# Loop order of the matmuls in the tensor engine's general 1024-deep projection unit

A Trainium2 kernel in raw Bass, reviewed for correctness before it was run.

## The reference

~~~python
import math
import jax, jax.numpy as jnp
from jax import lax
import numpy as np
D_MODEL = 1024
BATCH = 1
SEQ = 1024
DEPTH = 2
DEC_BATCH = 8
DEC_SEQ = 4
PAST_LEN = 256
PAGE_SIZE = 128
N_A_LAYERS = DEPTH // 2
N_B_LAYERS = DEPTH - N_A_LAYERS
D_RNN = D_MODEL
N_RG_BLOCKS = 8
RG_BLOCK = D_RNN // N_RG_BLOCKS
RG_CONV_W = 4
RG_C = 8.0
HEAD_DIM = 64
N_HEADS = D_MODEL // (2 * HEAD_DIM)
D_K = N_HEADS * 2 * HEAD_DIM
D_V = N_HEADS * 2 * HEAD_DIM
ATTN_SCALE = HEAD_DIM ** -0.5
D_FF = 3 * D_MODEL
FFN_CONV_W = 3
N_BUCKETS = 32
MAX_DISTANCE = 128
Q_BLOCK = 128
EPS = 1e-6
NEG_INF = -1e30
kernel_name = 'yoco_rglru_diffattn_step'
def rmsnorm(x, g):
    xf = x.astype(jnp.float32)
    xf = xf * lax.rsqrt(jnp.mean(xf * xf, axis=-1, keepdims=True) + EPS)
    return (xf * g.astype(jnp.float32)).astype(x.dtype)
def causal_dwconv(x_full, w, b):
    width = w.shape[0]
    t_len = x_full.shape[1] - width + 1
    out = b
    for j in range(width):
        out = out + x_full[:, j:j + t_len] * w[j]
    return out
def block_diag(x, w, b):
    bsz, t_len, _ = x.shape
    xb = x.reshape(bsz, t_len, N_RG_BLOCKS, RG_BLOCK)
    return jnp.einsum('btnc,ncd->btnd', xb, w).reshape(bsz, t_len, D_RNN) + b
def rglru_mixer(x, h0, conv_buf, positions, w_in, conv_w, conv_b, w_a, b_a, w_x, b_x, lam, w_out):
    u = x @ w_in
    gate_branch, rec = u[..., :D_RNN], u[..., D_RNN:]
    x_full = jnp.concatenate([conv_buf.astype(rec.dtype), rec], axis=1)
    xc = causal_dwconv(x_full, conv_w, conv_b)
    new_buf = x_full[:, -(RG_CONV_W - 1):]
    r = jax.nn.sigmoid(block_diag(xc, w_a, b_a).astype(jnp.float32))
    i = jax.nn.sigmoid(block_diag(xc, w_x, b_x).astype(jnp.float32))
    log_a = -RG_C * r * jax.nn.softplus(-lam.astype(jnp.float32))
    reset = (positions == 0)[None, :, None]
    a = jnp.where(reset, 0.0, jnp.exp(log_a))
    mult = jnp.where(reset, 1.0, jnp.sqrt(-jnp.expm1(2.0 * log_a)))
    bterm = mult * i * xc.astype(jnp.float32)
    bterm = bterm.at[:, 0].add(a[:, 0] * h0.astype(jnp.float32))
    def combine(left, right):
        return (left[0] * right[0], right[0] * left[1] + right[1])
    _, h = lax.associative_scan(combine, (a, bterm), axis=1)
    y = (h.astype(x.dtype) * jax.nn.gelu(gate_branch)) @ w_out
    return y, h[:, -1].astype(x.dtype), new_buf
def conv_ffn(x, buf, w_up, conv_w, conv_b, w_down):
    u = x @ w_up
    u_full = jnp.concatenate([buf.astype(u.dtype), u], axis=1)
    uc = causal_dwconv(u_full, conv_w, conv_b)
    new_buf = u_full[:, -(FFN_CONV_W - 1):]
    val, gate = uc[..., :D_FF], uc[..., D_FF:]
    return (jax.nn.gelu(gate) * val) @ w_down, new_buf
def rel_bucket(rel):
    n = jnp.maximum(rel, 0)
    max_exact = N_BUCKETS // 2
    nf = jnp.maximum(n, 1).astype(jnp.float32)
    large = max_exact + (jnp.log(nf / max_exact) / math.log(MAX_DISTANCE / max_exact)
                         * (N_BUCKETS - max_exact)).astype(jnp.int32)
    large = jnp.minimum(large, N_BUCKETS - 1)
    return jnp.where(n < max_exact, n, large)
def diff_attn_core(q, q_pos, segments, rel_bias, lam):
    scores = []
    for k, v, k_pos in segments:
        s = jnp.einsum('bqhcd,bkhcd->bhcqk', q, k).astype(jnp.float32) * ATTN_SCALE
        rel = q_pos[:, None] - k_pos[None, :]
        bias = jnp.transpose(jnp.take(rel_bias, rel_bucket(rel), axis=0), (2, 0, 1)).astype(jnp.float32)
        s = jnp.where((rel >= 0)[None, None, None], s + bias[None, :, None], NEG_INF)
        scores.append(s)
    p = jax.nn.softmax(jnp.concatenate(scores, axis=-1), axis=-1)
    w = p[:, :, 0] - lam * p[:, :, 1]
    out = 0.0
    off = 0
    for k, v, k_pos in segments:
        n = k.shape[1]
        out = out + jnp.einsum('bhqk,bkhe->bqhe', w[..., off:off + n].astype(v.dtype), v)
        off += n
    return out
def diff_attn_layer(x, positions, segments, w_q, lq1, lk1, lq2, lk2, subln, w_o, rel_bias, layer_idx):
    bsz, t_len, _ = x.shape
    q = (x @ w_q).reshape(bsz, t_len, N_HEADS, 2, HEAD_DIM)
    lam_init = 0.8 - 0.6 * math.exp(-0.3 * layer_idx)
    lam = (jnp.exp(jnp.sum(lq1.astype(jnp.float32) * lk1.astype(jnp.float32)))
           - jnp.exp(jnp.sum(lq2.astype(jnp.float32) * lk2.astype(jnp.float32))) + lam_init)
    if t_len % Q_BLOCK == 0:
        nb = t_len // Q_BLOCK
        qb = jnp.moveaxis(q.reshape(bsz, nb, Q_BLOCK, N_HEADS, 2, HEAD_DIM), 1, 0)
        pb = positions.reshape(nb, Q_BLOCK)
        o = lax.map(lambda qp: diff_attn_core(qp[0], qp[1], segments, rel_bias, lam), (qb, pb))
        o = jnp.moveaxis(o, 0, 1).reshape(bsz, t_len, N_HEADS, 2 * HEAD_DIM)
    else:
        o = diff_attn_core(q, positions, segments, rel_bias, lam)
    o = rmsnorm(o, subln) * (1.0 - lam_init)
    return o.reshape(bsz, t_len, D_V) @ w_o
def shared_kv(x, kv_norm, w_kv):
    bsz, t_len, _ = x.shape
    kv = rmsnorm(x, kv_norm) @ w_kv
    k = kv[..., :D_K].reshape(bsz, t_len, N_HEADS, 2, HEAD_DIM)
    v = kv[..., D_K:].reshape(bsz, t_len, N_HEADS, 2 * HEAD_DIM)
    return k, v
def run_trunk(x, pos0, rg_h0, rg_buf0, ffn_buf0, past, p):
    t_len = x.shape[1]
    positions = pos0 + jnp.arange(t_len, dtype=jnp.int32)
    new_h, new_rbuf, new_fbuf = [], [], []
    segments = None
    k_new = None
    v_new = None
    for l in range(DEPTH):
        xn = rmsnorm(x, p['norm_mix'][l])
        if l < N_A_LAYERS:
            y, h_last, rbuf = rglru_mixer(xn, rg_h0[l], rg_buf0[l], positions,
                                          p['rg_w_in'][l], p['rg_conv_w'][l], p['rg_conv_b'][l],
                                          p['rg_w_a'][l], p['rg_b_a'][l], p['rg_w_x'][l], p['rg_b_x'][l],
                                          p['rg_lambda'][l], p['rg_w_out'][l])
            new_h.append(h_last)
            new_rbuf.append(rbuf)
        else:
            if l == N_A_LAYERS:
                k_new, v_new = shared_kv(x, p['kv_norm'], p['w_kv'])
                segments = [(k_new, v_new, positions)]
                if past is not None:
                    pk, pv = past
                    segments = [(pk, pv, jnp.arange(pk.shape[1], dtype=jnp.int32))] + segments
            j = l - N_A_LAYERS
            y = diff_attn_layer(xn, positions, segments, p['attn_w_q'][j], p['lam_q1'][j], p['lam_k1'][j],
                                p['lam_q2'][j], p['lam_k2'][j], p['attn_subln'][j], p['attn_w_o'][j],
                                p['rel_bias'], l)
        x = x + y
        y, fbuf = conv_ffn(rmsnorm(x, p['norm_ffn'][l]), ffn_buf0[l], p['ffn_w_up'][l],
                           p['ffn_conv_w'][l], p['ffn_conv_b'][l], p['ffn_w_down'][l])
        new_fbuf.append(fbuf)
        x = x + y
    return (rmsnorm(x, p['final_norm']), jnp.stack(new_h), jnp.stack(new_rbuf),
            jnp.stack(new_fbuf), k_new, v_new)
def setup_inputs(seed: int = 0) -> dict:
    key = jax.random.key(seed)
    ks = iter(jax.random.split(key, 48))
    f32 = jnp.float32
    def nrm(shape, scale):
        return jax.random.normal(next(ks), shape, f32) * scale
    n_pages = PAST_LEN // PAGE_SIZE
    used = DEC_BATCH * n_pages
    n_pool = used + max(1, used // 4)
    page_table = jax.random.permutation(next(ks), n_pool)[:used].reshape(DEC_BATCH, n_pages).astype(jnp.int32)
    u_lam = jax.random.uniform(next(ks), (N_A_LAYERS, D_RNN), f32, 0.9, 0.999)
    return {
        'x_prompt': nrm((BATCH, SEQ, D_MODEL), 1.0),
        'x_sample': nrm((DEC_BATCH, DEC_SEQ, D_MODEL), 1.0),
        'state_rglru_h': nrm((N_A_LAYERS, DEC_BATCH, D_RNN), 0.5),
        'state_rglru_conv': nrm((N_A_LAYERS, DEC_BATCH, RG_CONV_W - 1, D_RNN), 0.5),
        'state_ffn_conv': nrm((DEPTH, DEC_BATCH, FFN_CONV_W - 1, 2 * D_FF), 0.5),
        'cache_k': nrm((n_pool, PAGE_SIZE, N_HEADS, 2, HEAD_DIM), 1.0),
        'cache_v': nrm((n_pool, PAGE_SIZE, N_HEADS, 2 * HEAD_DIM), 1.0),
        'page_table': page_table,
        'rel_bias': nrm((N_BUCKETS, N_HEADS), 0.3),
        'norm_mix': 1.0 + nrm((DEPTH, D_MODEL), 0.02),
        'norm_ffn': 1.0 + nrm((DEPTH, D_MODEL), 0.02),
        'final_norm': 1.0 + nrm((D_MODEL,), 0.02),
        'rg_w_in': nrm((N_A_LAYERS, D_MODEL, 2 * D_RNN), D_MODEL ** -0.5),
        'rg_conv_w': nrm((N_A_LAYERS, RG_CONV_W, D_RNN), RG_CONV_W ** -0.5),
        'rg_conv_b': nrm((N_A_LAYERS, D_RNN), 0.02),
        'rg_w_a': nrm((N_A_LAYERS, N_RG_BLOCKS, RG_BLOCK, RG_BLOCK), RG_BLOCK ** -0.5),
        'rg_b_a': nrm((N_A_LAYERS, D_RNN), 0.1),
        'rg_w_x': nrm((N_A_LAYERS, N_RG_BLOCKS, RG_BLOCK, RG_BLOCK), RG_BLOCK ** -0.5),
        'rg_b_x': nrm((N_A_LAYERS, D_RNN), 0.1),
        'rg_lambda': jnp.log(u_lam / (1.0 - u_lam)),
        'rg_w_out': nrm((N_A_LAYERS, D_RNN, D_MODEL), D_RNN ** -0.5),
        'kv_norm': 1.0 + nrm((D_MODEL,), 0.02),
        'w_kv': nrm((D_MODEL, D_K + D_V), D_MODEL ** -0.5),
        'attn_w_q': nrm((N_B_LAYERS, D_MODEL, D_K), D_MODEL ** -0.5),
        'lam_q1': nrm((N_B_LAYERS, HEAD_DIM), 0.1),
        'lam_k1': nrm((N_B_LAYERS, HEAD_DIM), 0.1),
        'lam_q2': nrm((N_B_LAYERS, HEAD_DIM), 0.1),
        'lam_k2': nrm((N_B_LAYERS, HEAD_DIM), 0.1),
        'attn_subln': 1.0 + nrm((N_B_LAYERS, 2 * HEAD_DIM), 0.02),
        'attn_w_o': nrm((N_B_LAYERS, D_V, D_MODEL), D_V ** -0.5),
        'ffn_w_up': nrm((DEPTH, D_MODEL, 2 * D_FF), D_MODEL ** -0.5),
        'ffn_conv_w': nrm((DEPTH, FFN_CONV_W, 2 * D_FF), FFN_CONV_W ** -0.5),
        'ffn_conv_b': nrm((DEPTH, 2 * D_FF), 0.02),
        'ffn_w_down': nrm((DEPTH, D_FF, D_MODEL), D_FF ** -0.5),
    }
def reference(x_prompt, x_sample, state_rglru_h, state_rglru_conv, state_ffn_conv, cache_k, cache_v,
              page_table, rel_bias, norm_mix, norm_ffn, final_norm, rg_w_in, rg_conv_w, rg_conv_b,
              rg_w_a, rg_b_a, rg_w_x, rg_b_x, rg_lambda, rg_w_out, kv_norm, w_kv, attn_w_q,
              lam_q1, lam_k1, lam_q2, lam_k2, attn_subln, attn_w_o, ffn_w_up, ffn_conv_w,
              ffn_conv_b, ffn_w_down):
    p = {'rel_bias': rel_bias, 'norm_mix': norm_mix, 'norm_ffn': norm_ffn, 'final_norm': final_norm,
         'rg_w_in': rg_w_in, 'rg_conv_w': rg_conv_w, 'rg_conv_b': rg_conv_b, 'rg_w_a': rg_w_a,
         'rg_b_a': rg_b_a, 'rg_w_x': rg_w_x, 'rg_b_x': rg_b_x, 'rg_lambda': rg_lambda,
         'rg_w_out': rg_w_out, 'kv_norm': kv_norm, 'w_kv': w_kv, 'attn_w_q': attn_w_q,
         'lam_q1': lam_q1, 'lam_k1': lam_k1, 'lam_q2': lam_q2, 'lam_k2': lam_k2,
         'attn_subln': attn_subln, 'attn_w_o': attn_w_o, 'ffn_w_up': ffn_w_up,
         'ffn_conv_w': ffn_conv_w, 'ffn_conv_b': ffn_conv_b, 'ffn_w_down': ffn_w_down}
    dt = x_prompt.dtype
    bp = x_prompt.shape[0]
    yp, hp, rbp, fbp, kp, vp = run_trunk(
        x_prompt, 0,
        jnp.zeros((N_A_LAYERS, bp, D_RNN), dt),
        jnp.zeros((N_A_LAYERS, bp, RG_CONV_W - 1, D_RNN), dt),
        jnp.zeros((DEPTH, bp, FFN_CONV_W - 1, 2 * D_FF), dt),
        None, p)
    bs = x_sample.shape[0]
    past_len = page_table.shape[1] * cache_k.shape[1]
    past_k = jnp.take(cache_k, page_table, axis=0).reshape(bs, past_len, N_HEADS, 2, HEAD_DIM)
    past_v = jnp.take(cache_v, page_table, axis=0).reshape(bs, past_len, N_HEADS, 2 * HEAD_DIM)
    ys, hs, rbs, fbs, ks, vs = run_trunk(x_sample, past_len, state_rglru_h, state_rglru_conv,
                                         state_ffn_conv, (past_k, past_v), p)
    return (yp, ys, hp, rbp, fbp, kp, vp, hs, rbs, fbs, ks, vs)
_drawn_inputs = setup_inputs
def setup_inputs(seed=0):
    import zlib
    import numpy as np
    out = dict(_drawn_inputs(seed))
    spreads = {}
    factors = {'final_norm': 2.89, 'kv_norm': 2.723, 'lam_q1': 5.692, 'lam_k1': 8.0, 'attn_subln': 5.468}
    for name, (base, spread) in spreads.items():
        noise = np.random.default_rng([zlib.crc32(name.encode()), seed]).standard_normal(out[name].shape)
        drawn = base * np.exp(spread * noise) if base else spread * noise
        out[name] = __import__('jax').numpy.asarray(drawn.astype(out[name].dtype))
    for name, factor in factors.items():
        out[name] = (out[name] * factor).astype(out[name].dtype)
    return out
~~~

## The kernel before

This version passed the check below.

Parts that the change does not touch are left out, as marked.

~~~python
from contextlib import ExitStack
import numpy as np
import concourse.bass as bass
from concourse import mybir
P = 128
D = 1024
KT = D // P
SEQ = 1024
NB, NS = 8, 4
TS = NB * NS
T = SEQ + TS
NCH = 3
CH = T // NCH
PAST = 256
PAGE = 128
NPG = PAST // PAGE
NPOOL = 20
NH = 8
HD = 64
DFF = 3072
FT = DFF // P
GROUPS = FT // 2
RW = 4
FW = 3
EPS = 1e-6
NEG = -1e30
BUCKETS, MAXDIST = 32, 128
LAM_INIT = 0.8 - 0.6 * float(np.exp(-0.3))
U_RG = 0
U_OUT = U_RG + 2 * KT
U_F0 = U_OUT + KT
F_UNITS = 6 * GROUPS
U_A = U_F0 + F_UNITS
U_O = U_A + 3 * NH
U_F1 = U_O + KT
NU = U_F1 + F_UNITS
A_RG = 0
A_OUT = A_RG + 4 * KT
A_F0 = A_OUT + KT
F_ACCS = 12 * GROUPS
A_A = A_F0 + F_ACCS
A_O = A_A + 2
# ... lines 43 to 74 left out
AFTER = accs_after()
assert len(AFTER) == NU
C_GMIX0, C_GFFN0, C_GKV, C_GMIX1, C_GFFN1, C_GOUT = (8 * i for i in range(6))
C_RGW = 48
C_RGB = C_RGW + RW * KT
C_BA = C_RGB + KT
C_BX = C_BA + KT
C_LAM = C_BX + KT
C_SUB = C_LAM + KT
C_FW = C_SUB + 1
NFC = (FW + 1) * 2 * FT
NCOL = C_FW + 2 * NFC
REL0 = SEQ - 1
LINE = SEQ + P
SG = 4
QUARTERS = 4
QT = SEQ // QUARTERS
SBB = NB // SG
NKEY = PAST + NS
SCOLS = TS + PAST
TILES = (0, 1, 7, 6, 2, 3, 5, 4)
STEPS = NH * 8
LEAD = 24
FIRST = 28
RATE = 9
PRODUCTS = (3 * NH - 2) * NCH * KT
# ... lines 101 to 145 left out
EV = {e: n for n, e in enumerate(ring_order())}
BANK, TURN = places()
FINAL = 5 * KT
FLO = (0, 400, 800)
FW_ = (400, 400, 256)
def final_cols(c):
    return slice(FLO[c], FLO[c] + FW_[c])
def root_cols(c):
    return slice(FLO[c] // QUARTERS, (FLO[c] + FW_[c]) // QUARTERS)
def final_piece(n):
    return ((0, 1, 0, 1, 2)[n // KT], n % KT)
def final_index(c, o):
    return (2 + c) * KT + o
def program(nc, I, O, S):
    F32, F32R, I32 = mybir.dt.float32, mybir.dt.float32r, mybir.dt.int32
    ALU, ACT = mybir.AluOpType, mybir.ActivationFunctionType
    X_AXIS = mybir.AxisListType.X
    with ExitStack() as ctx:
# ... lines 164 to 172 left out
        X = sb("x", [P, KT, T])
        a0 = top[0]
        Y = sb("y", [P, KT, T])
        n0 = top[0]
        XNH = sb("xn_hi", [P, KT, T], F32R)
        XNL = sb("xn_lo", [P, KT, T], F32R)
        n1 = top[0]
        w0 = top[0]
        WRAW = sb("w_raw", [P, 2, KT, P])
        WHI = sb("w_hi", [P, 2, KT, P], F32R)
        WLO = sb("w_lo", [P, 2, KT, P], F32R)
        w1 = top[0]
        COL = sb("columns", [P, NCOL])
        ONES = sb("ones", [P, P])
        IDENT = sb("ident", [P, P])
        PICK = sb("first_rows", [P, P])
        EPSC = sb("eps", [P, 1])
        CARRY = sb("carriers", [P, 11])
        HBA = sb("half_b_a", [P, KT])
        HBX = sb("half_b_x", [P, KT])
        SP2 = sb("softplus_twice", [P, KT])
        SPM = sb("softplus_minus_4", [P, KT])
        SPT = sb("softplus_tmp", [P, 4, KT])
        NLAM = sb("neg_lambda", [P, 4])
        SUBG = sb("subln_scaled", [P, 1])
        CROW = sb("sample_row_factor", [P, 1])
        T8 = sb("tmp8", [P, NB])
        RST = sb("rg_conv_state", [P, KT, NB, RW - 1])
        H0 = sb("rg_h_state", [P, KT, NB])
        RTAIL = sb("rg_conv_tails", [P, KT, NB + 1, RW - 1])
        HTAIL = sb("rg_h_tails", [P, KT, NB + 1])
        r0 = top[0]
        RINV = sb("inverse_rms", [P, T])
        l0 = top[0]
        LINEW = 1088
        Z = [sb(f"line{i}", [P, LINEW]) for i in range(7)]
# ... lines 209 to 211 left out
        XCH = sb("xc_hi", [P, T], F32R)
        XCL = sb("xc_lo", [P, T], F32R)
        c1 = top[0]
        QP = sb("q_padded", [P, 272])
        f0 = top[0]
        FST = sb("ffn_state", [P, 2 * FT, NB, FW - 1])
        FTAIL = sb("ffn_tails", [P, 2 * FT, NB + 1, FW - 1])
        g0 = top[0]
        GRAW = sb("gate_w_raw", [P, 2, 2, P])
        GHI = sb("gate_w_hi", [P, 2, 2, P], F32R)
        GLO = sb("gate_w_lo", [P, 2, 2, P], F32R)
        LAMV = at("lam_vectors", [P, 4, HD], F32, a0)
        LAMP = at("lam_products", [P, 2, HD], F32, a0 + 1024)
        TAB = at("bias_table", [BUCKETS + 1, NH], F32, a0 + 2048)
        HOT = at("one_hot", [BUCKETS + 1, LINE], F32, a0 + 4096)
        BLN = at("bias_line", [NH, LINE], F32, a0 + 4096 + 4 * LINE)
        CONVT = at("conv_tmp", [P, LINEW], F32,
                   n0 - 4 * LINEW)
        HHI = at("h_hi", [P, 4, T], F32R, a0)
        HLO = at("h_lo", [P, 4, T], F32R, a0 + 16 * T)
# ... lines 232 to 239 left out
        PICKS = at("first_rows_apart", [P, QUARTERS, P], F32, l0 + 4 * 4 * LINEW)
# ... lines 241 to 245 left out
        RT = at("roots_by_third", [P, CH], F32, l0 + 5 * 4 * LINEW)
        RQ = at("roots_by_quarter", [P, QT + TS], F32, l0 + 3 * 4 * LINEW)
        QHI, QLO, KHI, KLO = ([] for _ in range(4))
# ... lines 249 to 252 left out
        KC = xr("k_pages", [P, NB * NPG, PAGE])
        VC = xr("v_pages", [P, NB * NPG, P])
        KS = xr("k_sample", [P, TS])
        RAW = [yr(f"raw{p}", [P, T]) for p in range(2)]
        V = [yr(f"v{p}", [P, KT, P]) for p in range(2)]
        VS = yr("v_sample", [P, P])
        PR0 = [zr(f"probs0_{p}", [P, 512 + 512 * (p // 2)]) for p in range(4)]
        PR1 = [zr(f"probs1_{p}", [P, SEQ]) for p in range(2)]
        PR = (PR0, PR1)
        WTS = [zr(f"w_t{p}", [P, SEQ]) for p in range(2)]
        JUNK = zr("square_out", [P, P])
        OTB = [zr("o_t_head0", [P, 512]), cr("o_t_head1", [P, 512])]
        SPR = cr("sample_probs", [P, SCOLS])
        BIAS = cr("bias_strip", [P, 2, SEQ])
        SBI = cr("sample_bias", [P, SCOLS + NS])
        PT = cr("pages", [1, NB * NPG], I32)
        SMK = cr("sample_mask", [P, TS + 2])
        OQ = fr("o_q", [P, 2, 8, P])
        OSM = fr("o_sample", [P, NH, TS])
        OSQ = fr("o_sample_sq", [P, NH, TS])
        SW = fr("sample_w_t", [P, NPG, TS])
        SWN = fr("sample_w_new_t", [P, TS])
        SOUT = fr("sample_out", [P, SBB, P])
        SC1 = fr("sample_c1", [P, NPG, TS])
        SCN = fr("sample_c1_new", [TS, TS])
        MX = fr("minima", [P, 4, 2])
        SSUM = fr("sums", [P, 2, 2, 8])
        SQS = fr("square_sums", [P, 2, 8])
        SM = fr("small", [P, 4, 8])
        SST = fr("sample_stats", [P, 8])
        PS = ctx.enter_context(nc.psum_tensor("psum", [P, 8, 512], F32))
        def sem(name):
            return ctx.enter_context(nc.semaphore(name))
# ... lines 286 to 288 left out
        g_hi, g_lo = sem("g_hi"), sem("g_lo")
        acc_done = sem("acc_done")
        acc_free = [sem("acc_free0"), sem("acc_free1")]
        sq_done, sum_done, sum_mm, root_done = (
# ... lines 293 to 306 left out
        FS = [{n: sem(f"{n}{i}") for n in ("u_state", "u_used", "tap_done", "vc_ready", "gc_ready", "gg_ready",
# ... lines 308 to 340 left out
        def col(c, n=None):
            return COL[:, c:c + 1] if n is None else COL[:, bass.ds(n + c, 1)]
        XCS = (Z[0], XC1)
        def taps_line(n):
            return CONVT if n else Z[6]
        def as_acc(line):
            return line.rearrange("p (c t) -> p c t", c=NCH)
        def acc(a):
            s = a % 2
            return PS[:, 3 * s:3 * s + 3, 0:CH]
        def tile(region, k, i=None, m=1):
            if i is None:
                return region[:, k, :]
            return region[:, bass.ds(i * m + k, 1), :].rearrange("p a t -> p (a t)")
# ... lines 355 to 357 left out
        def val(base, i=None, m=0):
            return base if i is None else i * m + base
        def wait_acc(eng, a, i=None, m=0):
            eng.wait_ge(acc_done, val(a + 1, i, m))
        def wait_read(eng, a, i=None, m=0):
            eng.wait_ge(acc_free[a % 2], val(a // 2 + 1, i, m // 2))
# ... lines 364 to 392 left out
        def _(sp):
# ... lines 394 to 483 left out
            for h in range(NH - 2):
                sp.wait_ge(o_out, 32 * (h + 1))
                sp.dma_start(XNL[:, h, 0:SEQ].bitcast(F32), S["o"][:, h, :]).then_inc(o_back[h], 16)
            wait_event(sp, "output", NH - 1)
            sp.wait_ge(s_done, 16 * (NH - 1))
            sp.wait_ge(x_out, 16)
            sp.dma_start(X[:, :, :], S["x"]).then_inc(x_back, 16)
            pairs(U_O + 2, NU)
            for c, lo in ((c, lo) for c in range(NCH) for lo in range(0, KT, 2)):
                hi = lo + 2
                cols = final_cols(c)
                sp.wait_ge(yt_done, KT * c + hi)
                sp.dma_start(O["y"][:, lo:hi, cols], X[:, lo:hi, cols]).then_inc(y_out, 16)
            sp.wait_ge(y_out, 16 * NCH * KT // 2)
            sp.wait_ge(rg_out, 32)
            for s in range(2):
# ... lines 500 to 502 left out
        def _(pool):
# ... lines 504 to 509 left out
            def split(u, used, i=None, m=0, stride=0):
                s = u % 2
                if used:
                    pool.wait_ge(acc_done, val(used, i, stride))
                pool.wait_ge(w_in[s], val(16 * (u // 2 + 1), i, 8 * m))
                pool.tensor_scalar(WHI[:, s], WRAW[:, s], 1.0, 0.0, ALU.mult, ALU.add
                                   ).then_inc(w_hi, 1)
                pool.wait_ge(w_hi, val(u + 1, i, m))
                pool.tensor_tensor(WLO[:, s], WRAW[:, s], WHI[:, s].bitcast(F32), ALU.subtract
                                   ).then_inc(w_lo, 1)
            def straight(lo, hi):
# ... lines 521 to 535 left out
            def first_high():
                pool.wait_ge(w_in[0], 16)
                pool.tensor_scalar(WHI[:, 0], WRAW[:, 0], 1.0, 0.0, ALU.mult, ALU.add
                                   ).then_inc(w_hi, 1)
            def gates(n):
                if n >= 2:
                    pool.wait_ge(acc_done, acc_diag(n - 2) + 2)
                pool.wait_ge(g_in[n % 2], 16 * (n // 2 + 1))
                pool.tensor_scalar(GHI[:, n % 2], GRAW[:, n % 2], 1.0, 0.0, ALU.mult, ALU.add
# ... lines 545 to 560 left out
            def split_scaled(n):
                u = U_A + n
                s = u % 2
                if n < 4:
                    pool.wait_ge(acc_done, AFTER[u - 2])
                else:
                    pool.wait_ge(chunk_done, 3 * (n - 3))
# ... lines 568 to 572 left out
                pool.wait_ge(w_gain, n + 1)
                pool.tensor_scalar(WHI[:, s], WRAW[:, s], 1.0, 0.0, ALU.mult, ALU.add
                                   ).then_inc(w_hi, 1)
                pool.wait_ge(w_hi, u + 1)
                pool.tensor_tensor(WLO[:, s], WRAW[:, s], WHI[:, s].bitcast(F32), ALU.subtract
                                   ).then_inc(w_lo, 1)
            def low_qk(n):
                h, k = divmod(n, 3)
                hi, lo = ((QHI, QLO), (KHI, KLO))[k]
                pool.wait_ge(qkh_done, 2 * h + k + 1)
                pool.tensor_tensor(lo[h % 2][:, :], RAW[n % 2][:, 0:SEQ], hi[h % 2][:, :].bitcast(F32),
                                   ALU.subtract).then_inc(qkl_done, 1)
            for n in range(4):
                split_scaled(n)
            for n in range(2, 3 * NH - 2):
                split_scaled(n + 2)
                if n % 3 < 2:
                    low_qk(n)
            for n in (3 * NH - 2,):
                if n % 3 < 2:
                    low_qk(n)
            for j in range(2):
                pool.wait_ge(chunk_done, 3 * (3 * NH + j - 3))
                split(U_O + j, 0)
            pool.wait_ge(w_lo, U_O + 3)
            straight(U_O + 3, U_O + 4)
            turns(U_O + 4, 2, KT // 2 - 2)
            ffn(U_F1, F_UNITS - 2)
            for u in (NU - 2, NU - 1):
                s = u % 2
                if s:
                    pool.wait_ge(FS[1]["hl_ready"], 2 * GROUPS)
                else:
                    pool.wait_ge(FS[1]["u_used"], 4 * GROUPS)
                pool.wait_ge(w_in[s], 16 * (u // 2 + 1))
                pool.tensor_scalar(W2HI[s][:, :, :], WRAW[:, s], 1.0, 0.0, ALU.mult, ALU.add
                                   ).then_inc(w_hi, 1)
                pool.wait_ge(w_hi, u + 1)
                pool.tensor_tensor(W2LO[s][:, :, :], WRAW[:, s], W2HI[s][:, :, :].bitcast(F32),
                                   ALU.subtract).then_inc(w_lo, 1)
        @block.tensor
        def _(pe):
            def product(s, k, a, hi, lo, start, stop, whi=WHI, wlo=WLO):
                for c in range(NCH):
                    for w, r, first, final in ((whi, hi, True, False), (wlo, hi, False, False),
                                               (whi, lo, False, True)):
                        last = pe.matmul(PS[:, 3 * (a % 2) + c, 0:CH], w[:, s, k, :],
                                         r[:, c * CH:(c + 1) * CH],
                                         start=start and first, stop=stop and final)
                return last
            def unit(u, a, i=None, m=0, stride=0, lows=None, release=False):
                pe.wait_ge(w_lo, val(u + 1, i, m))
                wait_room(pe, a, i, stride)
                for k in range(KT):
                    if lows is not None:
                        pe.wait_ge(nlo_done, lows + k + 1)
                    last = product(u % 2, k, a, XNH[:, k, :], XNL[:, k, :], k == 0, k == KT - 1)
                    if release and k < KT - 1:
                        last.then_inc(xn_free, 1)
                last.then_inc(acc_done, 1)
            def norm_sum(r):
                if r:
                    pe.wait_ge(root_done, 2 * r)
                if r == 1:
                    pe.wait_ge(line_read, 1)
                pe.wait_ge(sum_done, (KT - 1) * (r + 1))
                pe.matmul(PS[:, 6, :], ONES[:, :], Z[2][:, 0:512], start=True, stop=True)
                pe.matmul(PS[:, 7, :], ONES[:, :], Z[2][:, 512:SEQ], start=True, stop=True)
                pe.matmul(PS[:, 2, CH:CH + TS], ONES[:, :], Z[2][:, SEQ:T], start=True, stop=True
                          ).then_inc(sum_mm, 1)
            def bias_line():
                pe.wait_ge(root_done, 2)
                pe.wait_ge(tab_in, 32)
                pe.wait_ge(dve_const, 1)
                for c in range(2):
                    last = pe.matmul(PS[0:NH, 6 + c, :], TAB[:, :], HOT[:, c * 512:(c + 1) * 512],
                                     start=True, stop=True)
                last.then_inc(line_mm, 1)
            def diag(n):
                pe.wait_ge(g_lo, n + 1)
                pe.wait_ge(xcl_ready, n + 1)
                for g in range(2):
                    a = acc_diag(n) + g
                    wait_room(pe, a)
                    product(n % 2, g, a, XCH[:, :], XCL[:, :], True, True, GHI, GLO
                            ).then_inc(acc_done, 1)
            pe.wait_ge(pool_const, 4)
            def first(j, ks):
                for k in ks:
                    for w, r in ((WHI, XNH), (WLO, XNH), (WHI, XNL)):
                        if w is WHI and r is XNH:
                            pe.wait_ge(nhi_done, k + 1)
                            pe.wait_ge(w_hi, j + 1)
                        elif r is XNH:
                            pe.wait_ge(w_lo, j + 1)
                        else:
                            pe.wait_ge(nlo_done, k + 1)
                        for c in range(NCH):
                            last = pe.matmul(PS[:, 3 * (acc_rec(j) % 2) + c, 0:CH], w[:, j, k, :],
                                             r[:, k, c * CH:(c + 1) * CH],
                                             start=(k == 0 and w is WHI and r is XNH),
                                             stop=(k == KT - 1 and r is XNL))
                    if k == KT - 1:
                        last.then_inc(acc_done, 1)
            first(0, (0, 1))
            first(1, (0, 1))
            for k in (2, 3):
                first(0, (k,))
                first(1, (k,))
            first(0, range(4, KT))
            norm_sum(0)
            first(1, range(4, KT))
            bias_line()
            unit(unit_gate(0), acc_gate(0))
# ... lines 687 to 694 left out
            diag(KT - 1)
            unit(unit_gate(KT - 1), acc_gate(KT - 1), release=True)
            def out_first(j, ks):
                for k in ks:
                    pe.wait_ge(nlo_done, KT + k + 1)
                    if k == 0:
                        pe.wait_ge(w_lo, U_OUT + j + 1)
                        wait_room(pe, A_OUT + j)
                    last = product(j, k, A_OUT + j, XNH[:, k, :], XNL[:, k, :], k == 0, k == KT - 1)
                    if k == KT - 1:
                        last.then_inc(acc_done, 1)
            out_first(0, range(0, 2))
            out_first(1, range(0, 4))
# ... lines 708 to 714 left out
            unit(U_OUT + KT - 2, A_OUT + KT - 2)
            unit(U_OUT + KT - 1, A_OUT + KT - 1, release=True)
            def ffn(l, u0, a0, lows, norm):
                def up(u, a, i=None, lows=None):
                    for j in range(4):
                        unit(u + j, a + j, i, 12, 24, lows if j == 0 else None)
                        if lows is not None and j == 0:
                            norm_sum(norm)
                def down(u, a, g, i=None):
                    pe.wait_ge(FS[l]["hl_ready"], val(2 * g + 2, i, 4))
                    for o in range(KT):
# ... lines 726 to 729 left out
                        for t in range(2):
                            h = 2 * (g % 2) + t
                            last = product(s, 2 * (o % 4) + t, a + o, HHI[:, h, :], HLO[:, h, :],
                                           t == 0, t == 1)
                        last.then_inc(acc_done, 1)
                up(u0, a0, lows=lows)
                for i in range(0, (GROUPS - 2) // 2):
                    for g in range(2):
# ... lines 738 to 745 left out
            ffn(0, U_F0, A_F0, 2 * KT, 1)
            unit(U_A, A_A, lows=3 * KT)
            pe.wait_ge(w_lo, U_A + 2)
            wait_room(pe, A_A + 1)
            for k in range(KT):
                last = product((U_A + 1) % 2, k, A_A + 1, XNH[:, k, :], XNL[:, k, :], k == 0,
                               k == KT - 1)
                if k == 6:
                    pe.wait_ge(root_done, 4)
                    pe.wait_ge(sum_done, (KT - 1) * 3)
                    for c in range(NCH):
                        sums = pe.matmul(PS[32 * c:32 * (c + 1), 6, 0:CH], ONES[:, 0:32],
                                         Z[2][:, c * CH:(c + 1) * CH], start=True, stop=True)
                    sums.then_inc(sum_mm, 1)
            last.then_inc(acc_done, 1)
            def spread_roots():
                pe.wait_ge(pick_set, 1 + QUARTERS)
                pe.wait_ge(third_ready, 1)
                wait_read(pe, A_A)
                for c in range(NCH):
                    rows = slice(32 * c, 32 * (c + 1))
                    last = pe.matmul(PS[:, (6, 7, 2)[c], 0:CH], PICK[rows, :], RT[rows, :],
                                     start=True, stop=True)
                last.then_inc(third_mm, 1)
            pos = [0]
            def fill(n):
                for j in range(pos[0], min(pos[0] + n, PRODUCTS)):
                    q, k = divmod(j, KT)
                    m, c = divmod(q, NCH)
                    if j == 0:
                        wait_read(pe, A_A)
# ... lines 777 to 780 left out
                    if c == 0 and k == 0:
                        pe.wait_ge(w_lo, U_A + 2 + m + 1)
                    s, cols = (U_A + m) % 2, slice(c * CH, (c + 1) * CH)
                    pe.matmul(PS[:, chunk_bank(q), 0:CH], WHI[:, s, k, :], XNH[:, k, cols],
                              start=(k == 0), stop=False)
                    pe.matmul(PS[:, chunk_bank(q), 0:CH], WLO[:, s, k, :], XNH[:, k, cols],
                              start=False, stop=False)
                    last = pe.matmul(PS[:, chunk_bank(q), 0:CH], WHI[:, s, k, :], XNL[:, k, cols],
                                     start=False, stop=(k == KT - 1))
                    if k == KT - 1:
                        last.then_inc(chunk_done, 1)
# ... lines 792 to 796 left out
            def scores(g):
# ... lines 798 to 808 left out
                for b in range(0, n, 512):
                    w = min(512, n - b)
                    for j, (q, k) in enumerate(((QHI, KHI), (QLO, KHI), (QHI, KLO))):
                        for c in range(2):
                            rows = slice(c * HD, (c + 1) * HD)
                            last = pe.matmul(PS[:, 2 + 2 * c + b // 512, 0:w],
                                             q[p][rows, i * P:(i + 1) * P], k[p][rows, b:b + w],
# ... lines 816 to 898 left out
            def project(k, j, chunks):
# ... lines 900 to 902 left out
                for c in chunks:
                    cols = slice(c * CH, (c + 1) * CH)
                    z = 3 * j + c
                    pe.matmul(PS[:, z, 0:CH], WHI[:, j, k, :], XNH[:, k, cols],
                              start=(k == 0), stop=False)
                    pe.matmul(PS[:, z, 0:CH], WLO[:, j, k, :], XNH[:, k, cols],
                              start=False, stop=False)
                    last = pe.matmul(PS[:, z, 0:CH], WHI[:, j, k, :], XNL[:, k, cols],
                                     start=False, stop=(k == KT - 1))
                if k == KT - 1:
                    last.then_inc(acc_done, 1)
            fill(KT)
            spread_roots()
# ... lines 916 to 943 left out
            pe.matmul(PS[:, z, 0:NH * TS], ONES[:, :], OSQ[:, :, :].rearrange("p h t -> p (h t)"),
                      start=True, stop=True).then_inc(ev_done, 1)
            pe.wait_ge(ttr_done, 2 * STEPS)
            for k in range(2):
# ... lines 948 to 958 left out
            for k in range(6):
                project(k, 0, (2,))
            project(6, 0, range(NCH))
            turn_output(NH - 1, 0)
            turn_output(NH - 1, 1)
            for k in range(6):
                project(k, 1, (2,))
            project(7, 0, range(NCH))
            for k in range(6, NH):
                project(k, 1, range(NCH))
            for s in range(2, KT):
                unit(U_O + s, A_O + s, release=(s == KT - 1))
            wait_event_read(pe, "ot", NH - 1, 0)
            wait_event_read(pe, "ot", NH - 1, 1)
            ffn(1, U_F1, A_F1, 5 * KT, 3)
            def final(n):
                c, o = final_piece(n)
                cols = final_cols(c)
                z = n % 6
                if n < 6:
# ... lines 979 to 983 left out
                for e in groups:
# ... lines 985 to 988 left out
                    whi, wlo = ((W2HI[u % 2], W2LO[u % 2]) if e else
                                (WHI[:, u % 2], WLO[:, u % 2]))
                    for t in range(2):
                        h, k = 2 * (g % 2) + t, 2 * (o % 4) + t
                        for w, r in ((whi, HHI), (wlo, HHI), (whi, HLO)):
                            first = e == groups[0] and t == 0 and w is whi and r is HHI
                            end = e == groups[-1] and t == 1 and r is HLO
                            last = pe.matmul(PS[:, z, 0:FW_[c]], w[:, k, :], r[:, h, cols],
                                             start=first, stop=end)
                last.then_inc(fin_done, 1)
            def final_sums(c, z, line, first, end):
                n = FW_[c] // QUARTERS
                for j in range(QUARTERS):
                    lo = FLO[c] + n * j
                    last = pe.matmul(PS[32 * j:32 * (j + 1), z, 0:n], ONES[:, 0:32],
                                     line[:, lo:lo + n], start=first, stop=end)
                if end:
                    last.then_inc(fin_mm, 1)
            def final_spread(c, z):
# ... lines 1008 to 1010 left out
                for j in range(QUARTERS):
                    last = pe.matmul(PS[:, z, n * j:n * (j + 1)], PICKS[:, j, :],
                                     RQ[:, root_cols(c)], start=True, stop=True)
                last.then_inc(fin_spread, 1)
            pe.wait_ge(root_done, 8)
            for n in range(FINAL):
                if n == final_index(1, 3):
                    pe.wait_ge(fin_sum, KT - 1)
                    final_sums(0, 6, Z[2], True, True)
                if n == final_index(2, 0):
                    final_spread(0, 7)
                if n == final_index(2, 2):
                    pe.wait_ge(fin_sum, 2 * (KT - 1))
                    pe.wait_ge(fin_root, 1)
                    final_sums(1, 6, Z[2], True, True)
                if n == final_index(2, 4):
                    final_spread(1, 6)
                final(n)
            pe.wait_ge(fin_read, FINAL - 5)
            pe.wait_ge(fin_sum, 2 * (KT - 1) + KT - 2)
            final_sums(2, 4, Z[2], True, False)
            pe.wait_ge(fin_sq, 3 * KT)
            final_sums(2, 4, Z[(KT - 1) % 2], False, True)
            pe.wait_ge(fin_read, FINAL - 4)
            final_spread(2, 5)
        @block.scalar
        def _(act):
# ... lines 1038 to 1042 left out
            def high(gain, k):
                act.activation(XNH[:, k, :], X[:, k, :], ACT.Copy, scale=col(gain + k)
                               ).then_inc(nhi_done, 1)
            def root(r):
                act.wait_ge(sum_mm, r + 1)
                act.activation(RINV[:, 0:SEQ].rearrange("p (b t) -> p b t", b=2), PS[:, 6:8, :],
                               ACT.Sqrt, bias=EPSC[:, :], scale=1.0 / D).then_inc(root_done, 1)
                act.activation(RINV[:, SEQ:T], PS[:, 2, CH:CH + TS], ACT.Sqrt, bias=EPSC[:, :],
                               scale=1.0 / D).then_inc(root_done, 1)
            def norm_after_units(r, a0, gain, released):
# ... lines 1053 to 1076 left out
            def weights_high(u):
# ... lines 1078 to 1081 left out
                if u >= 2:
                    wait_acc(act, AFTER[u - 2] - 1)
                act.activation(WHI[:, s], WRAW[:, s], ACT.Copy).then_inc(w_hi, 1)
            act.wait_ge(c_in, 16)
            for k in range(KT):
# ... lines 1087 to 1146 left out
            def y_high(k):
                act.wait_ge(y_done, k + 1)
                act.wait_ge(xn_free, k + 1) if k < KT - 1 else wait_acc(act, acc_gate(KT - 1))
                act.activation(XNH[:, k, :], Y[:, k, :], ACT.Copy).then_inc(nhi_done, 1)
            tap(0)
            xc_high(0)
# ... lines 1153 to 1196 left out
            def ffn(l, a0):
                q = FS[l]
                TMP = (Z[6], Z[3])
                def up(g, i=None):
                    for t in range(2):
                        f = 2 * g + t
                        for v in range(2):
                            n = 2 * f + v
                            if n >= 2:
                                act.wait_ge(q["u_used"], val(n - 1, i, 8))
                            src = (FST[:, v * FT + f] if i is None else
                                   FST[:, bass.ds(i * 4 + (v * FT + f), 1)].rearrange(
                                       "p a b s -> p (a b) s"))
# ... lines 1210 to 1216 left out
                            w = C_FW + l * NFC + v * FT + f
                            w0, wb = (col(w + j * 2 * FT, None if i is None else i * 4)
                                      for j in (0, FW))
                            m = SEQ + NB * (FW - 1 + NS)
# ... lines 1221 to 1242 left out
            for k in range(KT):
                wait_read(act, down_acc(A_F0, GROUPS - 1, k))
                act.activation(XNH[:, k, :], X[:, k, :], ACT.Copy).then_inc(nhi_done, 1)
            act.dma_start(S["x"], X[:, :, :]).then_inc(x_out, 16)
            for k in range(KT):
# ... lines 1248 to 1250 left out
            act.wait_ge(sum_mm, 3)
            act.activation(RT[0:32 * NCH, :], PS[0:32 * NCH, 6, 0:CH], ACT.Sqrt, bias=EPSC[0:32 * NCH, :],
                           scale=1.0 / D).then_inc(root_done, 2)
            act.wait_ge(third_mm, 1)
            act.activation(RINV[:, 0:2 * CH].rearrange("p (b t) -> p b t", b=2), PS[:, 6:8, 0:CH], ACT.Copy
                           ).then_inc(third_read, 1)
            def high_qk(n):
# ... lines 1258 to 1265 left out
            def sample_queries(h):
# ... lines 1267 to 1270 left out
                for c in range(2):
                    q = slice(c * HD, (c + 1) * HD)
                    for bb in range(SBB):
                        o = bb * (P + NS) + 8 * c
# ... lines 1275 to 1331 left out
            def output_high(h, half):
                e = ("ot", h, half)
                wait_event(act, *e)
                act.activation(XNH[:, h, 512 * half:512 * (half + 1)], PS[:, bank(e), :], ACT.Copy,
                               scale=SUBG[:, :]).then_inc(nhi_done if half else oth_done, 1)
            def sample_exponentials(h):
# ... lines 1338 to 1365 left out
            def high_o(h):
                act.wait_ge(o_back[h], 16)
                act.activation(XNH[:, h, 0:SEQ], XNL[:, h, 0:SEQ].bitcast(F32), ACT.Copy
                               ).then_inc(nhi_done, 1)
            high_qk(0)
# ... lines 1371 to 1419 left out
            act.wait_ge(son_done, 1)
            act.activation(XNH[:, :, SEQ:T], OSM[:, :, :], ACT.Copy, scale=SUBG[:, :]
                           ).then_inc(osh_done, 1)
            for g in range(STEPS - 3, STEPS):
# ... lines 1424 to 1432 left out
            def final_square(c, o):
                cols = final_cols(c)
                act.wait_ge(fin_read, final_index(c, o) + 1)
                if o >= 2:
                    act.wait_ge(fin_sum, (KT - 1) * c + max(1, o - 2))
                act.activation(Z[o % 2][:, cols], X[:, o, cols], ACT.Square).then_inc(fin_sq, 1)
            def final_root(c, z):
                act.wait_ge(fin_mm, c + 1)
                act.activation(RQ[:, root_cols(c)], PS[:, z, 0:FW_[c] // QUARTERS], ACT.Sqrt,
                               bias=EPSC[:, :], scale=1.0 / D).then_inc(fin_root, 1)
            act.activation(CARRY[:, 9:10], EPSC[:, :], ACT.Sqrt)
            for c in range(NCH):
                for o in range(KT):
                    if (c, o) == (1, 3):
# ... lines 1447 to 1452 left out
        def _(dve):
            step = Steps(dve, dve_step)
            MUL, ADD, SUB = ALU.mult, ALU.add, ALU.subtract
            def conv_first(src, tmp, taps, bias, hist):
                n = SEQ + NB * (hist + NS)
                if bias is not None:
                    step(dve.tensor_scalar(tmp[:, 0:n], src[:, 0:n], taps[0], bias, MUL, ADD))
                for j in range(1, hist):
# ... lines 1461 to 1469 left out
            def evac_line(a, line, hist, i=None, m=0):
                wait_acc(dve, a, i, m)
                b = 3 * (a % 2)
                c2, left = 2 * CH, SEQ - 2 * CH
                dve.tensor_tensor(line[:, hist:hist + c2].rearrange("p (c t) -> p c t", c=2),
                                  PS[:, b:b + 2, 0:CH],
                                  RINV[:, 0:c2].rearrange("p (c t) -> p c t", c=2), MUL)
                dve.tensor_tensor(line[:, hist + c2:hist + SEQ], PS[:, b + 2, 0:left],
# ... lines 1478 to 1493 left out
            def low(m, gain, k):
                dve.wait_ge(nhi_done, KT * m + k + 1)
                dve.scalar_tensor_tensor(XNL[:, k, :], X[:, k, :], col(gain + k),
                                         XNH[:, k, :].bitcast(F32), MUL, SUB).then_inc(nlo_done, 1)
            def inverse(r):
                dve.wait_ge(root_done, 2 * r + 2)
# ... lines 1500 to 1557 left out
            REC, TI, SQ, A_, G_ = Z[4], Z[1], Z[2], Z[3], Z[5]
# ... lines 1559 to 1703 left out
            def ffn(l, a0):
                q = FS[l]
                TMP = (Z[6], Z[3])
# ... lines 1707 to 1798 left out
            dve.wait_ge(root_done, 6)
            dve.reciprocal(RT[0:32 * NCH, :], RT[0:32 * NCH, :]).then_inc(third_ready, 1)
            dve.wait_ge(third_mm, 1)
            dve.tensor_copy(RINV[:, 2 * CH:T], PS[:, 2, 0:CH]).then_inc(third_read, 1)
            dve.wait_ge(third_read, 2)
            wait_read(dve, A_A)
# ... lines 1805 to 1825 left out
            def evac_chunks(upto):
                for q in range(taken[0], upto):
# ... lines 1828 to 1833 left out
                    if n % 3 == 0:
                        dve.scalar_tensor_tensor(RAW[n % 2][:, cols], PS[:, chunk_bank(q), 0:CH], -HD ** -0.5,
                                                 RINV[:, cols], MUL, MUL).then_inc(raw_done, 1)
                    else:
                        dve.tensor_tensor(RAW[n % 2][:, cols], PS[:, chunk_bank(q), 0:CH], RINV[:, cols], MUL
# ... lines 1839 to 1940 left out
            def low_o(h):
                dve.wait_ge(nhi_done, 4 * KT + h + 1)
                dve.tensor_tensor(XNL[:, h, 0:SEQ], XNL[:, h, 0:SEQ].bitcast(F32),
                                  XNH[:, h, 0:SEQ].bitcast(F32), SUB).then_inc(nlo_done, 1)
            def output_low(h, half):
                z = BANK["ot", h, half]
# ... lines 1947 to 1998 left out
            dve.scalar_tensor_tensor(XNL[:, :, SEQ:T], OSM[:, :, :], SUBG[:, :],
                                     XNH[:, :, SEQ:T].bitcast(F32), MUL, SUB).then_inc(osl_done, 1)
            output_rows(STEPS - 2)
            output_rows(STEPS - 1)
# ... lines 2003 to 2055 left out
_OUTPUTS = {
# ... lines 2057 to 2092 left out
def kernel(x_prompt, x_sample, state_rglru_h, state_rglru_conv, state_ffn_conv, cache_k, cache_v,
# ... lines 2094 to 2107 left out
    w = np.concatenate([
        rg, _weight_units(f["rg_w_out"][0]), _ffn_units(f["ffn_w_up"][0], f["ffn_w_down"][0]),
        qkv, _weight_units(f["attn_w_o"][0]),
        _ffn_units(f["ffn_w_up"][1], f["ffn_w_down"][1])])
    def cols(*vectors):
        return np.concatenate([_tiles(v) for v in vectors], 1)
    columns = cols(
# ... lines 2115 to 2138 left out
    I = {k: nc.dram_tensor(f"in_{k}", v.shape, dt.from_np(v.dtype), kind="ExternalInput").ap()
         for k, v in inputs.items()}
    O = {k: nc.dram_tensor(f"out_{k}", s, dt.float32, kind="ExternalOutput").ap()
         for k, s in _OUTPUTS.items()}
    S = {k: nc.dram_tensor(f"scratch_{k}", s, dt.float32, kind="Internal").ap()
# ... lines 2144 to 2161 left out
~~~

## The change

A projection unit multiplies one 128-column weight tile, split into high and low parts, with all 1056 columns and accumulates over eight contraction tiles into three PSUM banks. The change runs a unit that has neither per-tile waits nor per-tile releases one column third at a time. All 24 matmuls of one bank run together before the next bank is opened. Units that wait for `nlo_done` per tile or signal `xn_free` per tile keep the old contraction-outer order.

~~~diff
--- before.py
+++ after.py
@@ -622,8 +622,19 @@
                 return last
             def unit(u, a, i=None, m=0, stride=0, lows=None, release=False):
                 pe.wait_ge(w_lo, val(u + 1, i, m))
                 wait_room(pe, a, i, stride)
+                if lows is None and not release:
+                    s = u % 2
+                    for c in range(NCH):
+                        cols = slice(c * CH, (c + 1) * CH)
+                        for k in range(KT):
+                            for w, r, first, final in ((WHI, XNH, True, False), (WLO, XNH, False, False),
+                                                       (WHI, XNL, False, True)):
+                                last = pe.matmul(PS[:, 3 * (a % 2) + c, 0:CH], w[:, s, k, :], r[:, k, cols],
+                                                 start=first and k == 0, stop=final and k == KT - 1)
+                    last.then_inc(acc_done, 1)
+                    return
                 for k in range(KT):
                     if lows is not None:
                         pe.wait_ge(nlo_done, lows + k + 1)
                     last = product(u % 2, k, a, XNH[:, k, :], XNL[:, k, :], k == 0, k == KT - 1)
~~~

## The check

The check is the build for the chip, then a run in the instruction-level simulator with its race detector on. The run must end, and the outputs must be finite and agree with the reference within bounds. The ways it can end:

A. it passes
B. a data race: two accesses to the same memory (SBUF, PSUM or DRAM) that nothing orders, a PSUM bank conflict among them
C. a semaphore race: a wait that different increments can meet, or an increment or clear that is not ordered with a wait and can change what the wait sees
D. deadlock or hang: instructions wait on each other for ever, whether the build finds the cycle, the simulator stops, or the run times out
E. NaN or inf turns up in an output or on the way
F. wrong values: finite, but they differ from the reference by more than the check allows
G. a read of memory that was never written or still holds another tile's data, or an access out of bounds
H. the build refuses the kernel: no space, an operand or instruction that the hardware rules do not allow, or a check of the builder such as low-precision accumulation
I. the chip stops the program with an error

## The review, before the run

**What moves.** The old path ran `for k`, then `product`, which ran `for c` over three matmuls. The new branch runs `for c`, then `for k`, then the same three. Both issue 3 × 8 × 3 = 72 matmuls with the same operand pairs: (WHI, XNH), (WLO, XNH), (WHI, XNL). Only the interleaving between banks differs.

**Accumulation flags.** Bank `3 * (a % 2) + c` gets `start` once, at k = 0 on the WHI×XNH term, and `stop` once, at k = 7 on WHI×XNL. `product` combined `start and first` and `stop and final` to the same effect. The three thirds lie in three different banks. The Trainium skill's PSUM page says a starting matmul clears written-bits only in its own bank, so opening bank c+1 after bank c has closed harms nothing. Each output is 352 fp32, or 1408 bytes, inside a 2 KiB bank.

**Numerics.** Within each bank the order of additions is unchanged: k ascending, then the three terms. The sums should be identical bit for bit.

**Semaphores of a unit.** `acc_done` is incremented once, on the final matmul (c = 2, k = 7), which was also the final matmul before. Every consumer counts whole accumulations, so the counts are unchanged. Banks 0 and 1 now finish earlier relative to that increment, and the skill's TensorE page says matmuls complete in program order. The early `return` cannot skip `xn_free`, because the branch requires `not release`.

**Input readiness.** The branch touches all eight k tiles of XNH and XNL within its first 24 matmuls, instead of spread over 72. That would matter only if a wait stood inside the k loop. The one such wait is on `nlo_done`, and `lows is None` excludes it. Earlier PE code covers the rest, for example:
- `first(1, range(4, KT))` has waited for all eight tiles before `unit(unit_gate(0), ...)`.
- In `up`, the j = 0 unit takes `lows` on the first trip, and j = 1..3 follow it.
- The `U_O + s` units follow `project`, which has already read every k in all three chunks.

`pe.wait_ge(w_lo, ...)` covers the whole weight slot before the first matmul.

**Input reuse.** XN is overwritten after `xn_free` or after a unit's `acc_done`. The releasing units keep k outermost and come later in PE program order. Weight slots are refilled only after whole-unit counts. No consumer can see progress inside a non-releasing unit.

**PSUM reuse.** `wait_room` still precedes the first matmul, so all three banks are free before any is written. The doubtful place is bank 2, where `norm_sum` leaves its last 32 columns at `PS[:, 2, CH:CH + TS]` for ScalarE. The next slot-0 unit writes bank 2. In the FFN calls its room depends on the evacuation of the earlier slot-0 accumulation, and `evac_line` multiplies by RINV, which `root` produces from that very read. The chain therefore orders the read before the write. Bank 2 is also touched later in a unit than before: after 48 matmuls instead of 6.

**Scoping and shapes.** `first` and `final` are also function names in `_`, but in `unit` they are loop variables local to that function, as in `product`. `s`, `cols` and `last` are local too. `s = u % 2` stays a Python integer, because `u` is the base unit and `i` enters only through `val`. `r[:, k, cols]` is the slicing form that `fill` and `project` already use, with cols 0–352, 352–704 and 704–1056. Dtypes stay F32R on both sides. No caller shown uses a return value of `unit`.

**Least trusted place.** Bank 2's shared tail columns deserve the least trust, since `wait_room` itself is not shown. The change only delays that write and adds no new order of access.

Chances: A 95%, B 2%, C 0.5%, D 0.5%, E 0.3%, F 0.7%, G 0.3%, H 0.5%, I 0.2%.

Forecast: A.

## The result

The version passed the check. It also gave the right result on a Trainium2 chip.

## Why

**The sums are the same sums.** The old path reached `product` with `k == 0` and `k == KT - 1`. The new branch writes the same conditions out as `start=first and k == 0, stop=final and k == KT - 1`. For any one bank `3 * (a % 2) + c`, the 24 matmuls arrive in the old order: k from 0 to 7, and within each k the terms WHI·XNH, WLO·XNH, WHI·XNL. A unit still issues 3 × 8 × 3 = 72 matmuls. The exchange only decides how three independent accumulations interleave.

Had `start` been set from `first` alone, each k would have restarted the bank. On the chip only the k = 7 product would have survived, giving finite wrong values (not run).

**One completion signal per unit.** `last.then_inc(acc_done, 1)` stands after both loops, on the matmul with c = 2 and k = 7. Matmuls complete in program order, so banks c = 0 and c = 1 are finished when it fires. `wait_acc` waits for `a + 1`, one count per accumulation. An increment inside the `c` loop would have raised the count by three per unit and released readers early (not run).

**Operands read earlier than before.** The first column third of all eight k tiles of XNH and XNL is now read within the first 24 matmuls. The old body had only one per-tile input wait, `pe.wait_ge(nlo_done, lows + k + 1)`, and `lows is None` keeps those units on the old path. In the first `up` call of each FFN, unit j = 0 carries `lows`, so by its end PE has waited for all eight tiles before j = 1 starts. `first(1, range(4, KT))` does the same ahead of `unit(unit_gate(0), ...)`. Without the `lows` test, no wait in those units would have held PE's reads of XNL until the vector engine had written it (not run).

**Per-tile releases.** The test `not release` keeps the `xn_free` increments. Without it, the unit for `unit_gate(KT - 1)` would have run with no increment. ScalarE's `y_high(0)` waits for `xn_free` to reach 1, and PE's later `out_first` waits for `nlo_done` past `KT`, which, by the pattern of the printed `low`, follows from `y_high`. The two would have waited for ever (not run).

**PSUM slots.** `wait_room(pe, a, i, stride)` stands before the branch, so all three banks are claimed before the first write in either order. In the FFN calls the trip strides are 12 units and 24 accumulations, both even. The Python values `u % 2` and `a % 2` therefore hold on every trip.

**The shared tail of bank 2.** `norm_sum` writes `PS[:, 2, CH:CH + TS]`, columns 352 to 383, after the `lows` unit has closed its group there. `A_F0` is 40, so j = 0 uses banks 0 to 2, j = 1 uses banks 3 to 5, and j = 2 is the next writer of bank 2. Its room depends on accumulation `a0` being evacuated. `evac_line` multiplies by `RINV`, whose last 32 columns `root` makes from those same columns. The new order writes bank 2 after 48 matmuls of the unit instead of 6, so it moves the write later.

**What the evidence does not settle.** The passing run and the correct chip result show that the whole kernel held in those runs. No run isolates one guard or one unit. The body of `wait_room` is not printed, so the bank 2 chain rests partly on its name and on the passing race detector. Whether the new order is faster is not shown.

## On a chip

A simulator pass leaves open whether the chip's own written-bit clearing and bank access behave as modelled; the Trainium skill's PSUM page says wrongly shared bits give wrong numbers with no error, and that colliding accesses can return wrong data. Here the chip gave the right result, which closes that for the run made. Nothing shown speaks to speed.

## The review in hindsight

The forecast of A was right. The deciding steps were "Within each bank the order of additions is unchanged" together with the reading of the guard: "The one such wait is on `nlo_done`, and `lows is None` excludes it." Those two statements reduce the exchange to a reordering of independent banks, and the single `acc_done` increment, the `not release` test and `wait_room` cover the rest of the argument.

One sentence is incomplete: "XN is overwritten after `xn_free` or after a unit's `acc_done`." After the first FFN the printed gate is a third one, `wait_read(act, down_acc(A_F0, GROUPS - 1, k))`, a wait on the evacuation of a down product. That gate comes later than any `acc_done` of an up unit of that FFN, so the conclusion stands. The review should still have quoted it, because the FFN holds most of the units that take the new branch and none of them releases `xn_free`.

The worry over bank 2 was worked out to a definite order and correctly given little weight.

## What to carry to other kernels

When two loops around accumulating matmuls are exchanged, list every wait and every increment that stood inside the old inner or outer body, and check that the new order drops none of them that is needed. Then check that start and stop still follow the contraction index of each bank, and that the completion increment is on the last matmul issued. Finally, look for operands that are now read earlier and banks that are now written earlier, and find the wait that covers each.
